# High and low operand halves interleaved per feature tile: new SBUF layout for the activations and token sums, buffers re-placed to fit, matmul term order changed

A Trainium2 kernel in raw Bass, reviewed for correctness before it was run.

## The reference

~~~python
import math
import jax, jax.numpy as jnp
from jax import lax
import numpy as np
D_MODEL = 1024
BATCH = 1
SEQ = 512
DEPTH = 1
DEC_BATCH = 8
DEC_SEQ = 8
PAST_LEN = 4096
PAGE_SIZE = 128
EPS = 1e-6
D_FF = ((8 * D_MODEL // 3 + 127) // 128) * 128
GLA_WIDTH = D_MODEL // 2
GLA_HEADS = 4
GLA_DV = GLA_WIDTH // GLA_HEADS
GLA_DK = GLA_DV // 2
GLA_QK_WIDTH = GLA_HEADS * GLA_DK
GLA_GATE_RANK = 16
GLA_TAU = 16.0
GLA_CHUNK = 16
S5_WIDTH = D_MODEL - GLA_WIDTH
S5_P = 16
S5_GROUPS = S5_WIDTH // S5_P
S5_N = 64
S5_DT_MIN = 0.001
S5_DT_MAX = 0.1
MIX_WIDTH = GLA_WIDTH + S5_WIDTH
CROSS_HEADS = 4
CROSS_DH = D_MODEL // CROSS_HEADS
MEM_LEN = 256
IN_SIZES = (GLA_QK_WIDTH, GLA_QK_WIDTH, GLA_WIDTH, GLA_GATE_RANK, GLA_WIDTH, S5_WIDTH)
IN_WIDTH = sum(IN_SIZES)
SPLIT_POINTS = tuple(int(s) for s in np.cumsum(IN_SIZES)[:-1])
kernel_name = "hymba_gla_s5_macaron_decode_step"
def rms_norm(x, g):
    xf = x.astype(jnp.float32)
    y = xf * lax.rsqrt(jnp.mean(xf * xf, axis=-1, keepdims=True) + EPS)
    return (y * g.astype(jnp.float32)).astype(x.dtype)
def swiglu(x, w_gu, w_down):
    g, u = jnp.split(x @ w_gu, 2, axis=-1)
    return (jax.nn.silu(g) * u) @ w_down
def gla_recurrence(q, k, v, log_a, s0):
    bsz, t, h, _ = q.shape
    dv = v.shape[-1]
    n_chunks = -(-t // GLA_CHUNK)
    pad = n_chunks * GLA_CHUNK - t
    def to_chunks(a):
        a = jnp.pad(a, ((0, 0), (0, pad), (0, 0), (0, 0)))
        return a.reshape(bsz, n_chunks, GLA_CHUNK, h, a.shape[-1]).transpose(1, 0, 3, 2, 4)
    qc, kc, vc, lc = to_chunks(q), to_chunks(k), to_chunks(v), to_chunks(log_a)
    bc = jnp.cumsum(lc, axis=3)
    causal = jnp.tril(jnp.ones((GLA_CHUNK, GLA_CHUNK), dtype=bool))[:, :, None]
    def step(s, inp):
        qi, ki, vi, bi = inp
        o_inter = jnp.einsum('bhtd,bhde->bhte', qi * jnp.exp(bi), s)
        rel = bi[:, :, :, None, :] - bi[:, :, None, :, :]
        decay = jnp.exp(jnp.where(causal, rel, -jnp.inf))
        scores = jnp.einsum('bhtd,bhsd,bhtsd->bhts', qi, ki, decay)
        o_intra = jnp.einsum('bhts,bhse->bhte', scores, vi)
        b_last = bi[:, :, -1:, :]
        s_new = jnp.exp(b_last[:, :, 0, :])[..., None] * s + jnp.einsum(
            'bhsd,bhse->bhde', ki * jnp.exp(b_last - bi), vi)
        return s_new, o_inter + o_intra
    s_final, o = lax.scan(step, s0, (qc, kc, vc, bc))
    o = o.transpose(1, 0, 3, 2, 4).reshape(bsz, n_chunks * GLA_CHUNK, h, dv)[:, :t]
    return o, s_final
def s5_discretise(lambda_re, lambda_im, log_dt, b_re, b_im):
    lr = lambda_re.astype(jnp.float32)
    li = lambda_im.astype(jnp.float32)
    dt = jnp.exp(log_dt.astype(jnp.float32))[:, None]
    mag = jnp.exp(dt * lr)
    ab_re = mag * jnp.cos(dt * li)
    ab_im = mag * jnp.sin(dt * li)
    den = lr * lr + li * li
    coef_re = ((ab_re - 1.0) * lr + ab_im * li) / den
    coef_im = (ab_im * lr - (ab_re - 1.0) * li) / den
    br = b_re.astype(jnp.float32)
    bi = b_im.astype(jnp.float32)
    bb_re = coef_re[..., None] * br - coef_im[..., None] * bi
    bb_im = coef_re[..., None] * bi + coef_im[..., None] * br
    return ab_re, ab_im, bb_re, bb_im
def complex_affine_combine(e1, e2):
    a1r, a1i, b1r, b1i = e1
    a2r, a2i, b2r, b2i = e2
    return (a2r * a1r - a2i * a1i,
            a2r * a1i + a2i * a1r,
            a2r * b1r - a2i * b1i + b2r,
            a2r * b1i + a2i * b1r + b2i)
def s5_mixer(u, x0_re, x0_im, lambda_re, lambda_im, log_dt, b_re, b_im, c_re, c_im, d_skip, w_glu, b_glu):
    ab_re, ab_im, bb_re, bb_im = s5_discretise(lambda_re, lambda_im, log_dt, b_re, b_im)
    bu_re = jnp.einsum('btgp,gnp->btgn', u, bb_re)
    bu_im = jnp.einsum('btgp,gnp->btgn', u, bb_im)
    first_re = bu_re[:, :1] + (ab_re * x0_re - ab_im * x0_im)[:, None]
    first_im = bu_im[:, :1] + (ab_re * x0_im + ab_im * x0_re)[:, None]
    bu_re = jnp.concatenate([first_re, bu_re[:, 1:]], axis=1)
    bu_im = jnp.concatenate([first_im, bu_im[:, 1:]], axis=1)
    a_re = jnp.broadcast_to(ab_re, bu_re.shape)
    a_im = jnp.broadcast_to(ab_im, bu_im.shape)
    _, _, xr, xi = lax.associative_scan(complex_affine_combine, (a_re, a_im, bu_re, bu_im), axis=1)
    y = (jnp.einsum('btgn,gpn->btgp', xr, c_re.astype(jnp.float32))
         - jnp.einsum('btgn,gpn->btgp', xi, c_im.astype(jnp.float32))
         + d_skip.astype(jnp.float32) * u)
    z = jax.nn.gelu(y)
    out = z * jax.nn.sigmoid(jnp.einsum('btgp,gpq->btgq', z, w_glu.astype(jnp.float32))
                             + b_glu.astype(jnp.float32))
    return out, xr[:, -1], xi[:, -1]
def memory_kv(mem, g_mem, w_ckv):
    bsz = mem.shape[0]
    k, v = jnp.split(rms_norm(mem, g_mem) @ w_ckv, 2, axis=-1)
    return (k.reshape(bsz, MEM_LEN, CROSS_HEADS, CROSS_DH),
            v.reshape(bsz, MEM_LEN, CROSS_HEADS, CROSS_DH))
def cross_attend(xn, mem_k, mem_v, w_cq, w_co):
    bsz, t, _ = xn.shape
    q = (xn @ w_cq).reshape(bsz, t, CROSS_HEADS, CROSS_DH)
    s = jnp.einsum('bthd,bmhd->bhtm', q, mem_k).astype(jnp.float32) * (CROSS_DH ** -0.5)
    p = jax.nn.softmax(s, axis=-1).astype(mem_v.dtype)
    o = jnp.einsum('bhtm,bmhd->bthd', p, mem_v).reshape(bsz, t, D_MODEL)
    return o @ w_co
def trunk_layer(x, s_gla0, s5_re0, s5_im0, mem_k, mem_v, w):
    bsz, t, _ = x.shape
    f32 = jnp.float32
    h = x + 0.5 * swiglu(rms_norm(x, w['g_ffn1']), w['w_ffn1_gu'], w['w_ffn1_down'])
    u = rms_norm(h, w['g_mix'])
    q, k, v, zg, r, us5 = jnp.split(u @ w['w_in'], SPLIT_POINTS, axis=-1)
    q = q.reshape(bsz, t, GLA_HEADS, GLA_DK).astype(f32) * (GLA_DK ** -0.5)
    k = k.reshape(bsz, t, GLA_HEADS, GLA_DK).astype(f32)
    v = v.reshape(bsz, t, GLA_HEADS, GLA_DV).astype(f32)
    log_a = jax.nn.log_sigmoid(zg.astype(f32) @ w['w_gla_gate'].astype(f32)
                               + w['b_gla_gate'].astype(f32)) / GLA_TAU
    log_a = log_a.reshape(bsz, t, GLA_HEADS, GLA_DK)
    o, s_gla = gla_recurrence(q, k, v, log_a, s_gla0.astype(f32))
    o = rms_norm(o, w['g_gla_out']) * jax.nn.silu(r.reshape(bsz, t, GLA_HEADS, GLA_DV).astype(f32))
    o_s5, s5_re, s5_im = s5_mixer(
        us5.reshape(bsz, t, S5_GROUPS, S5_P).astype(f32), s5_re0.astype(f32), s5_im0.astype(f32),
        w['s5_lambda_re'], w['s5_lambda_im'], w['s5_log_dt'], w['s5_b_re'], w['s5_b_im'],
        w['s5_c_re'], w['s5_c_im'], w['s5_d'], w['s5_w_glu'], w['s5_b_glu'])
    mix = jnp.concatenate([o.reshape(bsz, t, GLA_WIDTH), o_s5.reshape(bsz, t, S5_WIDTH)], axis=-1)
    h = h + mix.astype(x.dtype) @ w['w_out']
    h = h + cross_attend(rms_norm(h, w['g_cross']), mem_k, mem_v, w['w_cq'], w['w_co'])
    h = h + 0.5 * swiglu(rms_norm(h, w['g_ffn2']), w['w_ffn2_gu'], w['w_ffn2_down'])
    return h, s_gla, s5_re, s5_im
def setup_inputs(seed: int = 0) -> dict:
    key = jax.random.key(seed)
    ks = iter(jax.random.split(key, 48))
    f32 = jnp.float32
    def nrm(shape, scale):
        return jax.random.normal(next(ks), shape, f32) * scale
    def gain(shape):
        return jnp.ones(shape, f32) + nrm(shape, 0.02)
    L = DEPTH
    inp = {}
    inp['x_prompt'] = nrm((BATCH, SEQ, D_MODEL), 1.0)
    inp['x_sample'] = nrm((DEC_BATCH, DEC_SEQ, D_MODEL), 1.0)
    inp['state_gla'] = nrm((L, DEC_BATCH, GLA_HEADS, GLA_DK, GLA_DV), 1.0)
    inp['state_s5_re'] = nrm((L, DEC_BATCH, S5_GROUPS, S5_N), 0.1)
    inp['state_s5_im'] = nrm((L, DEC_BATCH, S5_GROUPS, S5_N), 0.1)
    inp['cache_mem_k'] = nrm((L, DEC_BATCH, MEM_LEN, CROSS_HEADS, CROSS_DH), 1.0)
    inp['cache_mem_v'] = nrm((L, DEC_BATCH, MEM_LEN, CROSS_HEADS, CROSS_DH), 1.0)
    inp['mem_prompt'] = nrm((BATCH, MEM_LEN, D_MODEL), 1.0)
    inp['g_ffn1'] = gain((L, D_MODEL))
    inp['w_ffn1_gu'] = nrm((L, D_MODEL, 2 * D_FF), D_MODEL ** -0.5)
    inp['w_ffn1_down'] = nrm((L, D_FF, D_MODEL), D_FF ** -0.5)
    inp['g_mix'] = gain((L, D_MODEL))
    inp['w_in'] = nrm((L, D_MODEL, IN_WIDTH), D_MODEL ** -0.5)
    inp['w_gla_gate'] = nrm((L, GLA_GATE_RANK, GLA_QK_WIDTH), GLA_GATE_RANK ** -0.5)
    inp['b_gla_gate'] = nrm((L, GLA_QK_WIDTH), 0.1)
    inp['g_gla_out'] = gain((L, GLA_DV))
    inp['s5_lambda_re'] = -0.5 + nrm((L, S5_GROUPS, S5_N), 0.01)
    inp['s5_lambda_im'] = (math.pi * jnp.broadcast_to(jnp.arange(S5_N, dtype=f32), (L, S5_GROUPS, S5_N))
                           + nrm((L, S5_GROUPS, S5_N), 0.01))
    inp['s5_log_dt'] = jax.random.uniform(next(ks), (L, S5_GROUPS), f32,
                                          math.log(S5_DT_MIN), math.log(S5_DT_MAX))
    inp['s5_b_re'] = nrm((L, S5_GROUPS, S5_N, S5_P), (2.0 * S5_P) ** -0.5)
    inp['s5_b_im'] = nrm((L, S5_GROUPS, S5_N, S5_P), (2.0 * S5_P) ** -0.5)
    inp['s5_c_re'] = nrm((L, S5_GROUPS, S5_P, S5_N), (2.0 * S5_N) ** -0.5)
    inp['s5_c_im'] = nrm((L, S5_GROUPS, S5_P, S5_N), (2.0 * S5_N) ** -0.5)
    inp['s5_d'] = nrm((L, S5_GROUPS, S5_P), 1.0)
    inp['s5_w_glu'] = nrm((L, S5_GROUPS, S5_P, S5_P), S5_P ** -0.5)
    inp['s5_b_glu'] = nrm((L, S5_GROUPS, S5_P), 0.1)
    inp['w_out'] = nrm((L, MIX_WIDTH, D_MODEL), MIX_WIDTH ** -0.5)
    inp['g_cross'] = gain((L, D_MODEL))
    inp['g_mem'] = gain((L, D_MODEL))
    inp['w_cq'] = nrm((L, D_MODEL, D_MODEL), D_MODEL ** -0.5)
    inp['w_ckv'] = nrm((L, D_MODEL, 2 * D_MODEL), D_MODEL ** -0.5)
    inp['w_co'] = nrm((L, D_MODEL, D_MODEL), D_MODEL ** -0.5)
    inp['g_ffn2'] = gain((L, D_MODEL))
    inp['w_ffn2_gu'] = nrm((L, D_MODEL, 2 * D_FF), D_MODEL ** -0.5)
    inp['w_ffn2_down'] = nrm((L, D_FF, D_MODEL), D_FF ** -0.5)
    inp['g_final'] = gain((D_MODEL,))
    return inp
def reference(x_prompt, x_sample, state_gla, state_s5_re, state_s5_im, cache_mem_k, cache_mem_v,
              mem_prompt, g_ffn1, w_ffn1_gu, w_ffn1_down, g_mix, w_in, w_gla_gate, b_gla_gate,
              g_gla_out, s5_lambda_re, s5_lambda_im, s5_log_dt, s5_b_re, s5_b_im, s5_c_re, s5_c_im,
              s5_d, s5_w_glu, s5_b_glu, w_out, g_cross, g_mem, w_cq, w_ckv, w_co, g_ffn2,
              w_ffn2_gu, w_ffn2_down, g_final):
    bp = x_prompt.shape[0]
    f32 = jnp.float32
    hp, hs = x_prompt, x_sample
    gla_p, re_p, im_p, mk_p, mv_p = [], [], [], [], []
    gla_s, re_s, im_s = [], [], []
    for l in range(DEPTH):
        w = {
            'g_ffn1': g_ffn1[l], 'w_ffn1_gu': w_ffn1_gu[l], 'w_ffn1_down': w_ffn1_down[l],
            'g_mix': g_mix[l], 'w_in': w_in[l], 'w_gla_gate': w_gla_gate[l], 'b_gla_gate': b_gla_gate[l],
            'g_gla_out': g_gla_out[l], 's5_lambda_re': s5_lambda_re[l], 's5_lambda_im': s5_lambda_im[l],
            's5_log_dt': s5_log_dt[l], 's5_b_re': s5_b_re[l], 's5_b_im': s5_b_im[l],
            's5_c_re': s5_c_re[l], 's5_c_im': s5_c_im[l], 's5_d': s5_d[l], 's5_w_glu': s5_w_glu[l],
            's5_b_glu': s5_b_glu[l], 'w_out': w_out[l], 'g_cross': g_cross[l], 'w_cq': w_cq[l],
            'w_co': w_co[l], 'g_ffn2': g_ffn2[l], 'w_ffn2_gu': w_ffn2_gu[l], 'w_ffn2_down': w_ffn2_down[l],
        }
        mk, mv = memory_kv(mem_prompt, g_mem[l], w_ckv[l])
        hp, sg, sr, si = trunk_layer(
            hp,
            jnp.zeros((bp, GLA_HEADS, GLA_DK, GLA_DV), f32),
            jnp.zeros((bp, S5_GROUPS, S5_N), f32),
            jnp.zeros((bp, S5_GROUPS, S5_N), f32),
            mk, mv, w)
        gla_p.append(sg); re_p.append(sr); im_p.append(si); mk_p.append(mk); mv_p.append(mv)
        hs, sg, sr, si = trunk_layer(hs, state_gla[l], state_s5_re[l], state_s5_im[l],
                                     cache_mem_k[l], cache_mem_v[l], w)
        gla_s.append(sg); re_s.append(sr); im_s.append(si)
    y_prompt = rms_norm(hp, g_final)
    y_sample = rms_norm(hs, g_final)
    return (y_prompt, y_sample,
            jnp.stack(gla_p), jnp.stack(re_p), jnp.stack(im_p), jnp.stack(mk_p), jnp.stack(mv_p),
            jnp.stack(gla_s), jnp.stack(re_s), jnp.stack(im_s))
_drawn_inputs = setup_inputs
def setup_inputs(seed=0):
    import zlib
    import numpy as np
    out = dict(_drawn_inputs(seed))
    spreads = {}
    factors = {'g_ffn1': 5.317,
     'g_gla_out': 36.258,
     's5_lambda_re': 63.246,
     's5_c_re': 28.823,
     's5_c_im': 27.763,
     's5_b_glu': 89.583,
     'g_cross': 31.514,
     'g_mem': 7.47,
     'g_ffn2': 7.599,
     'g_final': 25.48,
     's5_w_glu': 3.209}
    for name, (base, spread) in spreads.items():
        noise = np.random.default_rng([zlib.crc32(name.encode()), seed]).standard_normal(out[name].shape)
        drawn = base * np.exp(spread * noise) if base else spread * noise
        out[name] = __import__('jax').numpy.asarray(drawn.astype(out[name].dtype))
    for name, factor in factors.items():
        out[name] = (out[name] * factor).astype(out[name].dtype)
    return out
~~~

## The kernel before

This version passed the check below.

Parts that the change does not touch are left out, as marked.

~~~python
import math
from contextlib import ExitStack
import concourse.bass as bass
from concourse import mybir
F32 = mybir.dt.float32
F32R = mybir.dt.float32r
I32 = mybir.dt.int32
ALU = mybir.AluOpType
ACT = mybir.ActivationFunctionType
AX = mybir.AxisListType.X
P = 128
D = 1024
KD = D // P
TP, NB, BT = 512, 8, 8
TS = NB * BT
T = TP + TS
TH = T // 2
NT = (T + P - 1) // P
F = 2816
FT = F // P
FGROUPS = (8, 8, 6)
EPS = 1e-6
H, DK, DV, RANK = 4, 64, 128, 16
TAU = 16.0
CH = 64
LEVELS = (1, 2, 4, 8, 16, 32)
NCH = TP // CH
# ... lines 28 to 31 left out
M = 256
CD = 256
TWO_PI = 6.283185307179586
PI_A, PI_B = 6.28125, 0.0019350051879882812
PI_C = TWO_PI - PI_A - PI_B
LN2_HI, LN2_LO = 0.693359375, -2.12194440054690581e-4
ROUND = 12582912.0
MW = 10752
C_ID, C_SCAN, C_MASK, C_CHUNK, C_BATCH = 0, P, P + T, P + T + 7 * CH, P + T + 7 * CH + C5P
C_END = C_BATCH + NB
G_FFN1, G_MIX, G_CROSS, G_FFN2, G_FINAL, G_MEM = range(6)
def hymba_kernel(nc, A, O, consts):
    with ExitStack() as ctx:
        def sb(name, shape, dt=F32):
            return ctx.enter_context(nc.sbuf_tensor(name, shape, dt))
        def alias(name, floats, dt=F32):
            with nc.sbuf_tensor(name, [P, floats], dt) as t:
                return t
        sems = {}
        def S(name):
            if name not in sems:
                sems[name] = ctx.enter_context(nc.semaphore(name))
            return sems[name]
        cst = sb("cst", [P, C_END])
        ident = cst[:, C_ID:C_ID + P]
        level_mask = cst[:, C_MASK:C_MASK + 7 * CH].bitcast(I32).rearrange("p (l t) -> p l t", l=7)
        chunk_keep = cst[:, C_CHUNK:C_CHUNK + C5P]
        batch_rows = cst[:, C_BATCH:C_BATCH + NB]
        eps = sb("eps", [P, 1])
        mean_d = sb("mean_d", [P, P])
        gains = sb("gains", [P, 6, KD])
        h = sb("h", [P, KD, T])
        Xs = alias("Xs", 2 * KD * T)
        xh = sb("xh", [P, KD, T], F32R)
        xl = sb("xl", [P, KD, T], F32R)
        Hs = alias("Hs", 2 * KD * T)
        yh = sb("yh", [P, KD, T], F32R)
        yl = sb("yl", [P, KD, T], F32R)
        raw = sb("raw", [P, 4, KD * P])
        one = sb("one", [P, 1])
        wh = sb("wh", [P, 2, KD * P], F32R)
        wl = sb("wl", [P, 2, KD * P], F32R)
        acc = sb("acc", [P, NT * P])
        sq = sb("sq", [P, 2, T])
        R = sb("R", [P, T])
        gua = sb("gua", [P, 3, T])
        gs, us, act = (gua[:, i, :] for i in range(3))
        mst = sb("mst", [P, 24])
        ARr = alias("ARr", 16 * T + MW, F32R)
        AR = sb("AR", [P, 16 * T + MW])
        PR = AR[:, 0:16 * T].rearrange("p (f t) -> p f t", t=T)
        MM = AR[:, 16 * T:16 * T + MW]
        def view(base, at, *dims):
            n = 1
            for d in dims:
                n *= d
            v = base[:, at:at + n]
            if len(dims) == 1:
# ... lines 90 to 93 left out
        PS = ctx.enter_context(nc.psum_tensor("PS", [P, 8, 512], F32))
# ... lines 95 to 105 left out
        QP = view(Hs, 0, 2, T)
        KS = PR[:, 6:8, :]
        TOT = {1: zb, 2: gs.rearrange("p (f n) -> p f n", f=2), 4: view(MM, 10384, 2, T // 4), 8: view(MM, 8896, 2, T // 8),
               16: view(MM, 10672, 2, TP // 16), 32: view(MM, 9040, 2, TP // 32), 64: view(MM, 10736, 2, NCH)}
        vtok = view(MM, 4608, NT, H * DV)
        zg = gs[:]
        zt = sq[:]
        wgate = view(MM, 8896, H * DK)
        GATE_ROWS = (0, 32, 64, 112)
        bgate = view(MM, 9152, 2)
        ggla = view(MM, 9154, 1)
        wzg = view(MM, 9168, KD, RANK)
        Sall = view(Xs, 0, 2, NCH + 1, DV)
        S0 = view(Xs, 2304, 2, NB, DV)
        o_tok = view(Xs, 4352, 18, DV)
        ktok = view(Xs, 6912, NT, 2 * P)
        kem = view(Xs, 8192, NB, 2, DK)
        QM = view(MM, 9168, 2, NB, TS)
        SCp = view(MM, 7168, H, 4, CH)
        SCs = view(MM, 8192, 2, CH)
        osq = view(Hs, 4608, 18, DV)
        oss, oms, oroot, otmp = (view(MM, 10304 + 20 * i, 18) for i in range(4))
        og = view(AR, 4 * T, H, T)
        CA = view(MM, 0, G, L5 + 1, P5)
        tc = view(MM, 4608, G, C5P)
        sg = view(MM, 6656, G, C5P)
        sm = view(cst, C_SCAN, 15, G)
        x0 = view(MM, 9776, NB, G)
        s1 = view(MM, 10032, NB, G)
        bglu = view(MM, 10288, 4)
        Win = view(Hs, 0, G, P)
        TT = view(Hs, 4096, G, P)
        bU, bV, BV, Bb = (view(AR, 512 * i, G, P5) for i in range(4))
        cU, cV = (view(AR, 2048 + 512 * i, G, P5) for i in range(2))
        pr, pi = (view(AR, 3072 + 288 * i, G, L5 + 1) for i in range(2))
        prr, pir = (view(AR, 3648 + 256 * i, G, L5) for i in range(2))
        x0s = view(AR, 4160, NB, G)
        dd = AR[0:P5, 4416:4416 + G]
        prep = AR[:, 4448:5120]
        WT = view(AR, 5120, G, L5, P5)
        Kt = AR[0:P5, 5120:9216].rearrange("p (g j) -> p g j", g=G)
        ktmp = AR[0:P5, 0:G * P5].rearrange("p (g q) -> p g q", g=G)
        nat = view(MM, 5120, 4, P)
        nat2 = view(MM, 5632, 4, P)
        gnat = nat2[0:6 * KD, 2, :]
        x0n = view(MM, 6144, 2, P)
        x0sn = view(MM, 6400, 2, P)
        u2 = view(AR, 0, G, C5)
        UT = AR[0:C5, 8 * T:8 * T + 4096].rearrange("p (g s q) -> p g s q", g=G, s=L5)
        zin = view(Hs, 0, G, C5P)
        zz = view(Hs, 2048, G, C5P)
        dw_buf = [view(Hs, 8192 + 512 * i, 448) for i in range(2)]
        Y2 = Hs[0:C5, 0:4096].rearrange("p (t j) -> p t j", t=L5)
        XS = view(AR, 12 * T, G, C5)
        keep5 = view(AR, 12 * T, G, C5P)
        wglu = view(Hs, 8704, 4, P)
        zT = view(Hs, 4608, 4, T)
        sig, sog = (view(MM, 1280, T), us), (gs, act)
        s1o = view(MM, 8448, 3, P)
        Snew = view(AR, 4 * T, 2, NB, DV)
        KVT = view(MM, 0, 16, M)
        KVN = view(MM, 4096, 2, 2 * D)
        VT = view(MM, 2048, 2, D)
        V_BANK = ((0, 2), (1, 2))
        mh = view(ARr, 8 * T, KD, M)
        ml = view(ARr, 0, KD, M)
        mnat = view(MM, 2048, 2, D)
        msq = view(MM, 0, D)
        mdiag = view(MM, 1024, 2, P)
        qT = PR[:, 0:8, :]
        PT = view(AR, 8 * T, H, 2, TP)
        KB = [view(Hs, 2048 * i, 2, D) for i in range(4)]
        KB += [view(Xs, 4096, 2, D), view(Xs, 6144, 2, D), KB[0], KB[1]]
        VB = [KB[2], KB[3], KB[4], KB[5], view(MM, 0, 2, D), view(MM, 2048, 2, D), view(AR, 2048, 2, D), KB[4]]
        KBT = [[view(Hs, 8192, 2, M), view(Hs, 8704, 2, M), view(AR, 8704, 2, M), view(MM, 10240, 2, M)],
               [view(Xs, 2048 + 512 * i, 2, M) for i in range(4)]]
        pp = view(Xs, 0, H, M)
        att = view(Xs, 1024, 16)
        os = view(Xs, 1040, 2, M)
        attd = view(Xs, 1552, 16)
        ppd = view(Xs, 8192, 2, M)
        qz = view(MM, 8192, KD, NB, 4 * BT)
        PTz = view(AR, 0, 2, H, NB, 4 * BT)
        ROWS = dict(prompt=(1, 2, 4, 5), decode=(3, 6))
        EXPS = dict(prompt=(4, 8, 13, 17), decode=(9, 18))
        TURNS = dict(prompt=(1, 2, 3, 5), decode=(4, 6))
        HK, PLAIN = KD // 2, {(1, 0): 4, (2, 0): 1, (1, 2): FGROUPS[2]}
        xg = view(MM, 7168, HK, T)
        tok_h, tok_l = view(ARr, 0, HK, 4, TH), view(ARr, 8 * T, HK, 4, TH)
        tok_hf, tok_f = tok_h.bitcast(F32), view(AR, 8 * T, HK, 4, TH)
        kept = [view(acc, 0, 2, TH), view(cst, C_SCAN + 15 * G, 2, TH)]
        sum3 = view(MM, 10240, HK, P)
        sums124 = bank(4, 3, HK * P)
        e1, e2, e4, e5 = (sq[:, i // 2, i % 2 * TH:i % 2 * TH + TH] for i in range(4))
        A11, A12, S1, S2, S4, A22, S3 = range(7)
        def operand(v, j, low):
            if j >= A22:
                return (xl if low else xh)[:, 0:HK, TH + P * (j - A22):TH + P * (j - A22 + 1)]
            return view(ARr, 16 * T + 1024 * (5 * (v % 2) + j) + 512 * low, HK, P)
        def operands(v, j, n, low):
            return view(ARr, 16 * T + 1024 * (5 * (v % 2) + j), n, 1024)[:, :, 512 * low:512 * low + 512]
        yy = PR[:, 0:8, :]
        YB = (4, 6, 0, 2, 4)
        LEAVE = (1, 3, 2, 4, 0)
        yo = view(MM, 0, NT, D)
        yst = view(MM, NT * D, 3, NT)
        xsq = gua.rearrange("p i t -> p (i t)")[:, 0:D]
        xdiag = sq[:, 0, :]
# ... lines 214 to 244 left out
        FIRST_UNIT = [0]
# ... lines 246 to 248 left out
        SECOND = (1, FIRST_FFN2, FIRST_FFN2 + 1)
# ... lines 250 to 279 left out
        POINT = {name: i + 1 for names in (
            ("c_mm", "x0_mm", "kt_mm", "zg_mm", "z_mm", "s1_mm", "kvs_mm"),
            ("bb_ok", "tables_ok", "q_ok", "keep_ok", "ptz_zero"),
            ("ktd_ok", "wzg_ok", "zg_ok", "scan_ok", "s1_ok", "sp_ok", "s1o_ok", "qp_ok", "qm_ok", "oms_ok"))
            for i, name in enumerate(names)}
        def level_count(r):
            return 3 * r if r <= 4 else 12 + 2 * (r - 4)
        block = ctx.enter_context(nc.Block())
        class Mark:
            def __init__(self, eng):
                self.eng, self.n = eng, {}
            def __call__(self, ins, name, by=1):
                ins.then_inc(S(name), by)
                self.n[name] = self.n.get(name, 0) + by
                self.eng.wait_ge(S(name), self.n[name])
        def chunk(t, k):
            return t[:, bass.ds(k, 1), :].rearrange("p a t -> p (a t)")
        @block.sync
        def _(e):
            def load_x(k):
                e.dma_start(xin[:, 0:4, k * P:(k + 2) * P],
                            A["x_prompt"][0, :, k * P:(k + 2) * P].rearrange("(n p) d -> p n d", p=P)).then_inc(kb_in[k // 2], 16)
            def parameters(i):
                with nc.allow_non_contiguous_dma(reason="16-column rows of w_in, small parameters"):
                    if i == 1:
                        for a in range(2):
                            e.dma_start(nat2[0:G, 0, a * 64:(a + 1) * 64], A["s5_lambda_re"][0]).then_inc(S("d_s5"), 16)
                            e.dma_start(nat2[0:G, 1, a * 64:(a + 1) * 64], A["s5_lambda_im"][0]).then_inc(S("d_s5"), 16)
                        e.dma_start(sm[:, 0, :], A["s5_log_dt"].broadcast_to([P, G])).then_inc(S("d_s5"), 16)
                    if 2 <= i <= 3:
                        a = i - 2
                        part = A[("s5_b_re", "s5_b_im")[a]][0].rearrange("g n p -> n g p")
# ... lines 312 to 415 left out
            for m, j in enumerate(LEAVE):
# ... lines 417 to 420 left out
                else:
                    e.dma_start(O["y_s"].rearrange("b t d -> (b t) d"), yo[0:TS, 4, :]).then_inc(y_out, 16)
            e.wait_ge(y_out, 16 * NT)
        @block.gpsimd
        def _(e):
            e.memset(mean_d[:], 1.0 / D).then_inc(s_const, 1)
            e.memset(eps[:], EPS).then_inc(s_const, 1)
            e.memset(one[:], 1.0).then_inc(s_const, 1)
            e.memset(acc[:, T:], 0.0).then_inc(s_const, 1)
            e.memset(mst[:], 1.0).then_inc(s_const, 1)
            def sums(m):
                if m > 1:
                    e.wait_ge(acc_ready, 8 * (m - 1))
                e.wait_ge(ss, m)
                e.memset(acc[:, 0:T], 0.0).then_inc(acc_zero, 1)
                e.wait_ge(acc_zero, m)
                for k in range(KD - 1 if m == 4 else KD):
                    e.wait_ge(sq_ready, 8 * (m - 1) + k + 1)
                    if 8 * (m - 1) + k:
                        e.wait_ge(acc_ready, 8 * (m - 1) + k)
                    e.tensor_tensor(acc[:, 0:T], acc[:, 0:T], sq[:, k % 2, :], ALU.add).then_inc(acc_ready, 1)
            mark = Mark(e)
            TTT, TSC = e.tensor_tensor, e.tensor_scalar
# ... lines 444 to 617 left out
        @block.tensor
        def _(e):
            mark = Mark(e)
            def mm(out, lhsT, rhs, start=True, stop=True, **kw):
                return e.matmul(out, lhsT, rhs, start=start, stop=stop, **kw)
            def dense(n, par, K, xa, xb, width=TH, parts=2, ready=None, inside=None, each=None, ahead=False):
                e.wait_ge(w_lo, seq(n) + 3)
                if not ahead:
                    e.wait_ge(ps_free, seq(n) + 1)
                b0 = 6 if ahead else 2 * par
                last = None
                for i in range(K):
                    k = i
                    if ready:
                        e.wait_ge(ready[0], ready[1] + i + 1)
                    for wi, (w, x) in enumerate(((wh, xa), (wh, xb), (wl, xa))):
                        for j in range(parts):
                            last = mm(bank(b0 + j, width), w[:, par, k * P:(k + 1) * P],
                                      x[:, k, j * width:(j + 1) * width],
                                      start=(i == 0 and wi == 0), stop=(i == K - 1 and wi == 2))
                    if inside and i == inside[1]:
                        inside[0]()
                    if each:
                        each(i)
                last.then_inc(mm_done, 1)
            def dense_group(gi, xa, xb, ready=None, in_first=None, **kw):
                g = groups[gi]
                first = 0
                if ready or in_first:
                    first = 2
                    dense(g["n0"], 0, g["K"], xa, xb, ready=ready, inside=in_first and (in_first, KD - 3), **kw)
                    dense(g["n0"] + 1, 1, g["K"], xa, xb, **kw)
                for i in range(first, g["n"]):
                    dense(g["n0"] + i, i % 2, g["K"], xa, xb, **kw)
# ... lines 652 to 654 left out
            def rms(m):
# ... lines 656 to 658 left out
                e.wait_ge(acc_ready, 8 * m)
                mean_squares(acc, mean_d, 4).then_inc(ss, 1)
            def spread_roots():
                for j in range(NT):
# ... lines 663 to 706 left out
                for r in range(8):
                    if r >= 2:
                        e.wait_ge(S(("win_a", "s5_v")[r % 2]), r // 2)
                    for j in range(4):
                        last = e.transpose(bank(4 + r % 2, P, at=j * P), WT[:, 4 * r + j, :, :].rearrange("p s q -> p (s q)"), ident)
                    last.then_inc(S("win_mm"), 1)
                    if r == 1:
                        for i in range(8):
                            for q in range(4):
                                g = 8 * q + i
                                last = mm(PS[32 * q:32 * q + P5, 6 + i // 4, (i % 4) * P:(i % 4 + 1) * P], Bb[:, g, :],
                                          CA[:, g, 0:L5, :].rearrange("p j q -> p (j q)"), skip_group_check=True)
                        last.then_inc(S("pe_points"), 1)
            def product(v, j, b, x_h, x_l, begins=True):
                for k in range(HK):
                    for wi, (low, x) in enumerate(((0, x_h), (0, x_l), (1, x_h))):
                        last = mm(bank(b, TH), operand(v, j, low)[:, k, :], x[:, k, :], start=begins and k == 0 and wi == 0,
                                  stop=k == HK - 1 and wi == 2, skip_group_check=True)
                last.then_inc(S("pr_done"), 1)
            def unit(v):
                n, first, U = units[v], v in FIRST_UNIT, u_bank(v)
                lo, hi, lo_t, hi_t = slice(0, HK), slice(HK, KD), slice(0, TH), slice(TH, T)
                base = HK if v >= FIRST_FFN2 else 0
                e.wait_ge(S("lo_a"), 2 * v + 1)
                if v == 0:
                    e.wait_ge(S("prep_in"), 4)
                if first:
                    e.wait_ge(ps_free, seq(n) + 1)
                if v >= 2:
                    e.wait_ge(S("c_ok"), 2 * v - 2)
                product(v, A11, U, xh[:, lo, lo_t], xl[:, lo, lo_t])
                if first:
                    if v:
# ... lines 740 to 878 left out
            def glu(f):
                if f == 0:
                    e.wait_ge(S("zt_ok"), L5 // 2)
                    e.wait_ge(S("zt_a"), L5 // 2)
                    e.wait_ge(S("glu_in"), 16 * 9)
                    e.wait_ge(S("vtok_ok"), NT)
                if f >= 2:
                    e.wait_ge(S("sig_ok"), f - 1)
# ... lines 887 to 927 left out
            TURN_K = (6, 7, 1, 3, 6)
# ... lines 929 to 973 left out
            def chunk_states(f):
                e.wait_ge(S("ktok_ok"), NT)
                if f == 0:
                    e.wait_ge(S("lev_ok"), level_count(4))
# ... lines 978 to 1078 left out
                else:
                    memory_values(n0 + i, i)
                gated(i)
            n0 = groups[W_OUT]["n0"]
            MIXED = (4, 5, 6, 7, 0, 2, 1, 3)
            def mix_part(b, i0, i1):
                n = n0 + b
                if i0 == 0:
                    e.wait_ge(w_lo, seq(n) + 3)
                    e.wait_ge(ps_free, seq(n) + 1)
                    if b == 0:
                        e.wait_ge(S("v_ok"), 3)
                for i in range(i0, i1):
                    k = MIXED[i]
                    e.wait_ge(S("mix_ok"), i + 1)
                    for wi, (w, x) in enumerate(((wh, yh), (wh, yl), (wl, yh))):
                        for j in range(2):
                            last = mm(bank(2 * b + j, TH), w[:, b, k * P:(k + 1) * P], x[:, k, j * TH:(j + 1) * TH],
                                      start=(i == 0 and wi == 0), stop=(i == KD - 1 and wi == 2))
                if i1 == KD:
                    last.then_inc(mm_done, 1)
            mix_part(0, 0, 4)
            turn_decode_output()
            turn_outputs(0)
            turn_outputs(1)
            e.wait_ge(S("og_ok"), 1)
            mix_part(1, 0, 4)
            mix_part(0, 4, KD)
            sample_products()
            mix_part(1, 4, KD)
            for i in range(2, KD):
                dense(n0 + i, i % 2, KD, yh, yl)
            def turn_kv(r):
                if r >= 4:
# ... lines 1113 to 1280 left out
        def _(e):
            mark = Mark(e)
            def conv(n):
                if n >= len(blocks) or n in sevens:
                    return
                K = blocks[n][0]["K"]
                e.wait_ge(raw_in[n % 4], 16 * (n // 4 + 1))
                e.wait_ge(mm_done, seq(n) + 1)
                e.activation(wh[:, n % 2, 0:K * P], raw[:, n % 4, 0:K * P], ACT.Copy).then_inc(w_hi, 1)
            def group(gi, body, hook=None):
                g = groups[gi]
# ... lines 1292 to 1301 left out
            def norm_in(m, i, par):
# ... lines 1303 to 1307 left out
                if m < 4:
                    e.activation(chunk(xh, k), chunk(h, k), ACT.Copy,
                                 scale=gains[:, gain_of[m], bass.ds(k, 1)]).then_inc(x_hi, 1)
                e.activation(sq[:, par, :], chunk(h, k), ACT.Square).then_inc(sq_ready, 1)
                if m == 4 and k < KD - 1:
                    e.activation(chunk(yy, k), chunk(h, k), ACT.Copy,
                                 scale=gains[:, G_FINAL, bass.ds(k, 1)]).then_inc(S("yy_ok"), 1)
            def rms(m):
                if m == 3:
# ... lines 1317 to 1345 left out
            def tokens_high(k, base=0):
                kk = k % HK
                if k < HK:
                    e.wait_ge(S("t_sum"), base + kk + 1)
                    e.activation(tok_h[:, kk, 0, :], tok_f[:, kk, 0, :], ACT.Copy).then_inc(S("t_hi"), 1)
                else:
                    e.wait_ge(S("t_sum"), base + HK + 3 * kk + 3)
                    e.activation(tok_h[:, kk, 1:4, :], tok_f[:, kk, 1:4, :], ACT.Copy).then_inc(S("t_hi"), 1)
            def keep(v, done, out, b, **kw):
                e.wait_ge(S("pr_done"), 7 * v + done)
                e.activation(out, bank(b, TH), ACT.Copy, **kw).then_inc(S("e_ok"), 1)
            def unit(v):
                high_last(v)
# ... lines 1359 to 1373 left out
            def hidden_high(v):
                e.wait_ge(hid, before(v) + 1)
                e.activation(yh[:, tile_of(v), :], us[:], ACT.Copy).then_inc(hid_hi, 1)
            def hidden(i, n, par, g):
                if par == 0:
                    e.wait_ge(g_scaled, i + (g["f0"] + 1))
                    e.activation(act[:], gs[:], ACT.Silu).then_inc(g_act, 1)
                else:
                    e.wait_ge(hid, i + (g["f0"] + 1))
                    e.activation(chunk(yh, i), us[:], ACT.Copy).then_inc(hid_hi, 1)
            def second_half_high():
                e.wait_ge(S("kept_ok"), 2)
                for i in range(2):
                    e.activation(xh[:, 2 * i:2 * i + 2, TH:T], kept[i], ACT.Copy).then_inc(S("kept_ok"), 1)
            def seven_group(i):
                for v in range(FIRST_UNIT[i], FIRST_UNIT[i + 1]):
# ... lines 1390 to 1411 left out
            def first_norm(m):
# ... lines 1413 to 1415 left out
                for j in (3, 4):
                    row_squares(j)
                e.activation(roots, mst[:, 0:NT], ACT.Sqrt, bias=eps[:], scale=1.0 / D).then_inc(rt, 1)
            e.dma_start(ident, consts[:, C_ID:C_ID + P]).then_inc(S("mem_in"), 16)
            e.dma_start(xin[0:TS, 4, 0:2 * P], A["x_sample"].rearrange("b t d -> (b t) d")[:, 0:2 * P]).then_inc(S("s_x01"), 16)
# ... lines 1421 to 1429 left out
            for k in range(KD):
                xt = bank(2 + 2 * (k % 3), T)
                e.wait_ge(S("x_tr"), k + 1)
                e.activation(xh[:, k, :], xt, ACT.Copy, scale=gains[:, G_FFN1, k:k + 1]).then_inc(x_hi, 1)
                if k % 2 == 0:
                    e.activation(h[:, k, :], xt, ACT.Copy).then_inc(x_ev[0], 1)
# ... lines 1436 to 1452 left out
            for i in range(2):
                e.activation(kept[i], xg[:, 2 * i:2 * i + 2, TH:T], ACT.Copy).then_inc(S("kept_ok"), 1)
            hidden(0, 0, 0, groups[0])
            for k in range(HK):
# ... lines 1457 to 1503 left out
            def beside(b):
# ... lines 1505 to 1539 left out
                elif b == 12:
                    e.wait_ge(S("y_mm"), 8)
                    e.dma_start(mnat, A["mem_prompt"][0].rearrange("(j p) d -> p j d", p=P)).then_inc(S("mem_in"), 16)
                    for s, tiles, part in ((0, (), ()), (2, (0, 1), ()), (4, (2, 3), (0,)), (6, (4,), (1,))):
                        e.wait_ge(S("zt_mm"), s + 1)
                        e.activation(zT[:, :, s::L5], bank(4, 4, C5), ACT.Copy).then_inc(S("zt_a"), 1)
                        for j in tiles:
                            w = H * DV if j < 4 else 2 * DV
                            e.wait_ge(S("vtok_mm"), j + 1)
                            e.activation(vtok[:, j, 0:w], bank(6 + j % 2, w), ACT.Copy).then_inc(S("vtok_ok"), 1)
                        for j in part:
                            e.wait_ge(S("mem_in"), 32)
                            mark(e.activation(msq, mnat[:, j, :], ACT.Square, accum_out=mst[:, j:j + 1]), "act_own")
                    e.activation(mst[:, 2:4], mst[:, 0:2], ACT.Sqrt, bias=eps[:], scale=1.0 / D).then_inc(S("mrt"), 1)
                elif b == 13:
                    def mixed(f):
                        e.wait_ge(S("so_ok"), f + 1)
                        e.activation(yh[:, 4 + f, :], sog[f % 2], ACT.Copy).then_inc(S("mix_hi"), 1)
                    e.wait_ge(S("dve_points"), POINT["sp_ok"])
                    for f in range(4):
# ... lines 1560 to 1584 left out
            def gated(i):
# ... lines 1586 to 1591 left out
                elif i == 8:
                    e.wait_ge(S("ktok_ok"), NT)
                    for b in range(NB):
                        last = e.activation(kem[:, b, :, :], ktok[:, 4, 0:P].rearrange("p (f k) -> p f k", f=2), ACT.Copy, scale=batch_rows[:, b:b + 1])
                    last.then_inc(S("kem_ok"), 1)
                elif i == 11:
                    for m, B in enumerate((4, 0, 2, 1, 3)):
                        part = slice(4 * B, min(4 * B + 4, 18))
                        e.wait_ge(S("o_mm"), m + 1)
                        e.activation(osq[:, part, :], bank(3 if B == 4 else 4 + B, part.stop - part.start, DV), ACT.Square).then_inc(S("osq_ok"), 1)
                    mark(e.activation(mst[:, 5:6], eps[:], ACT.Sqrt), "act_own")
                elif i == 12:
                    e.wait_ge(S("dve_points"), POINT["oms_ok"])
                    e.activation(oroot, oms, ACT.Sqrt, bias=eps[:]).then_inc(S("ort"), 1)
                elif i in (14, 15):
                    for m in range(2 * i - 28, 2 * i - 26):
                        hd = (0, 2, 1, 3)[m]
                        e.wait_ge(S("og_ok"), m + 2)
                        e.activation(yh[:, hd, :], og[:, hd, :], ACT.Copy).then_inc(S("mix_hi"), 1)
            n0 = groups[KV]["n0"]
            e.wait_ge(ps_free, seq(n0) + 2)
# ... lines 1613 to 1627 left out
                    e.activation(VT[:, 1, 512 * c:512 * (c + 1)], bank(V_BANK[c][1], 512), ACT.Copy).then_inc(S("v_ok"), 1)
                    e.wait_ge(S("v_ok"), 2 * c + 2)
                    e.sem_inc(ps_free, 1)
                else:
                    conv(n0 + i + 2)
                    e.wait_ge(mm_done, seq(n0 + i) + 3)
                    e.sem_inc(ps_free, 1)
                if i < 14:
                    gated(i)
            gated(14)
            gated(15)
            def norm2(i, n, par):
                k = 2 * i + par
                if k == 0:
                    e.wait_ge(gla_out, 32)
                if k == 4:
                    e.wait_ge(S("snew_ok"), 2 * NB)
                    for f in range(2):
                        e.dma_start(O["gla_s"][0, :, 2 * f:2 * f + 2].rearrange("b q d e -> (q d) b e"),
                                    Snew[:, f, :, :]).then_inc(gla_out, 16)
                e.wait_ge(ps_free, seq(n) + 3)
                norm_in(2, i, par)
            group(W_OUT, norm2)
            def keep_memory(i, n, par):
                if n == groups[W_Q]["n0"]:
                    for j in range(2):
                        e.activation(KVN[:, j, D:2 * D], VT[:, j, :], ACT.Copy).then_inc(S("v_nat"), 1)
                if n == groups[W_Q]["n0"] + 3:
                    e.wait_ge(S("nat_ok"), 4)
                    e.wait_ge(S("v_nat"), 2)
                    for j in range(2):
# ... lines 1659 to 1680 left out
            def values_high(f):
                if f == 0:
                    e.wait_ge(S("pvs_mm"), 4)
                e.wait_ge(S("pv_mm"), f + 1)
                e.activation(yh[:, f, 0:TP], bank(4 + f % 2, TP), ACT.Copy).then_inc(S("pv_hi"), 1)
            e.wait_ge(gla_out, 64)
            keep_keys(0)
# ... lines 1688 to 1732 left out
            e.wait_ge(ss, 5)
            e.activation(yst[:, 0, :], bank(1, NT), ACT.Sqrt, bias=eps[:]).then_inc(rt, 1)
            e.wait_ge(S("yst_ok"), 1)
            for m, j in enumerate(LEAVE):
# ... lines 1737 to 1742 left out
        def _(e):
            mark = Mark(e)
            TTT, TSC, STT, CP = e.tensor_tensor, e.tensor_scalar, e.scalar_tensor_tensor, e.tensor_copy
# ... lines 1746 to 1750 left out
            def conv(n):
                if n >= len(blocks) or n in sevens:
                    return
                K = blocks[n][0]["K"]
                e.wait_ge(w_hi, seq(n) + 1)
                TTT(wl[:, n % 2, 0:K * P], raw[:, n % 4, 0:K * P], wh[:, n % 2, 0:K * P].bitcast(F32), ALU.subtract).then_inc(w_lo, 1)
            def group(gi, body, hook=None, after=None):
                g = groups[gi]
# ... lines 1759 to 1791 left out
            def rms(m):
                if m == 0:
                    e.wait_ge(S("xsq_ok"), NT)
                    own(TSC(row_means, mst[:, 0:NT], 1.0 / D, None, ALU.mult))
                    e.wait_ge(rt, 1)
# ... lines 1797 to 1848 left out
            def tokens_low(k, base=0):
                kk = k % HK
                e.wait_ge(S("t_hi"), base + k + 1)
                if k < HK:
                    TTT(tok_l[:, kk, 0, :], tok_f[:, kk, 0, :], tok_hf[:, kk, 0, :], ALU.subtract).then_inc(S("t1_lo"), 1)
                else:
                    TTT(tok_l[:, kk, 1:4, :], tok_f[:, kk, 1:4, :], tok_hf[:, kk, 1:4, :], ALU.subtract).then_inc(S("t_lo"), 1)
            def token_sums(k, which=G_FFN1):
                kk, gain = k % HK, gains[:, which, k:k + 1]
                if k == HK:
                    mark.n["t_sum"] = HK if which == G_FFN1 else 5 * HK
                if k < HK:
                    e.wait_ge(S("xg_ok"), k + (1 if which == G_FFN1 else HK + 1))
                    TTT(tok_f[:, k, 0, :], xg[:, k, 0:TH], xg[:, k, TH:T], ALU.subtract).then_inc(S("t_sum"), 1)
                else:
                    mark(STT(tok_f[:, kk, 1, :], h[:, k, TH:T], gain, xg[:, kk, TH:T], ALU.mult, ALU.subtract), "t_sum")
                    mark(STT(tok_f[:, kk, 2, :], tok_f[:, kk, 1, :], -1.0, xg[:, kk, 0:TH], ALU.mult, ALU.subtract), "t_sum")
                    STT(tok_f[:, kk, 3, :], h[:, k, 0:TH], gain, tok_f[:, kk, 2, :], ALU.mult, ALU.add).then_inc(S("t_sum"), 1)
                    mark.n["t_sum"] += 1
            def finish(v):
                e.wait_ge(S("pr_done"), 7 * v + 7)
                e.wait_ge(S("e_ok"), 4 * v + 4)
                TTT(two(us[:]), two(sq[:, 1, :]), bank(u_bank(v), TH)[:, None, :].broadcast_to([P, 2, TH]), ALU.subtract).then_inc(S("c_ok"), 1)
                e.wait_ge(S("c_ok"), 2 * v + 2)
                own(TTT(us[:], us[:], R[:], ALU.mult))
                e.wait_ge(g_act, before(v) + 1)
                TTT(us[:], us[:], act[:], ALU.mult).then_inc(hid, 1)
            def hidden_low(v):
                f = tile_of(v)
                e.wait_ge(hid, before(v) + 1)
                e.wait_ge(hid_hi, before(v) + 1)
                TTT(yl[:, f, :], us[:], yh[:, f, :].bitcast(F32), ALU.subtract).then_inc(hid_lo, 1)
            def unit(v):
                nxt, going = after(v), v not in FIRST_UNIT
# ... lines 1883 to 1917 left out
            def second_half_low():
                e.wait_ge(S("kept_ok"), 4)
                for i in range(2):
                    TTT(xl[:, 2 * i:2 * i + 2, TH:T], kept[i], xh[:, 2 * i:2 * i + 2, TH:T].bitcast(F32), ALU.subtract).then_inc(S("kept_ok"), 1)
            def plain_low(i, n, par, g):
                if par:
                    e.wait_ge(hid, i + (g["f0"] + 1))
                    e.wait_ge(hid_hi, i + (g["f0"] + 1))
                    TTT(chunk(yl, i), us[:], chunk(yh, i).bitcast(F32), ALU.subtract).then_inc(hid_lo, 1)
            def seven_group(i, within=None):
                for v in range(FIRST_UNIT[i], FIRST_UNIT[i + 1]):
# ... lines 1929 to 2159 left out
            def advance(r):
                hs = LEVELS[r - 1]
                TL = T if hs <= 4 else TP
# ... lines 2163 to 2216 left out
            def split_mix(m):
                hd = (0, 2, 1, 3)[m]
                e.wait_ge(S("mix_hi"), 5 + m)
                TTT(yl[:, hd, :], og[:, hd, :], yh[:, hd, :].bitcast(F32), ALU.subtract).then_inc(S("mix_ok"), 1)
            def gated_outputs(hh):
                if hh == 0:
# ... lines 2223 to 2262 left out
            gated(15)
            def sample_states(k):
                e.wait_ge(S("pe_points"), POINT["kvs_mm"])
                f, b0 = k // 2, (k % 2) * 4
                for b in range(b0, b0 + 4):
                    STT(Snew[:, f, b, :], S0[:, f, b, :], TOT[8][:, f, TP // BT + b:TP // BT + b + 1],
                        PS[:, 4 + 2 * f + b // 4, (b % 4) * DV:(b % 4 + 1) * DV], ALU.mult, ALU.add).then_inc(S("snew_ok"), 1)
            n0 = groups[W_OUT]["n0"]
            for i in range(KD):
                n = n0 + i
                e.wait_ge(mm_done, seq(n) + 3)
                if i == 0:
                    e.wait_ge(ps_free, seq(n) + 2)
                STT(two(h[:, i, :]), halves(2 * (n % 2)), 1.0, two(h[:, i, :]), ALU.mult, ALU.add).then_inc(ps_free, 1)
                conv(n + 2)
                if i < 4:
                    sample_states(i)
                e.wait_ge(ps_free, seq(n) + 3)
                norm_in(2, i // 2, i % 2)
            def proj(f0):
                def body(i, n, par):
                    f = i * 2 + (f0 + par)
                    TTT(two(chunk(PR, f)), halves(2 * par), two(R[:]), ALU.mult).then_inc(ps_free, 1)
                return body
            def keep_memory(i, n, par):
                if n == groups[W_Q]["n0"] + 1:
                    for r in range(4):
                        e.wait_ge(S("nat_mm"), r + 1)
                        mark(CP(KVN[:, r // 2, (r % 2) * 512:(r % 2 + 1) * 512], bank(6 + r % 2, 512)), "nat_ok")
            e.wait_ge(gla_out, 64)
            group(W_Q, proj(0), hook=lambda: rms(2), after=keep_memory)
            def prompt_max(r):
# ... lines 2295 to 2410 left out
_INS = ["x_prompt", "x_sample", "state_gla", "state_s5_re", "state_s5_im", "cache_mem_k", "cache_mem_v", "mem_prompt",
# ... lines 2412 to 2414 left out
_OUTS = [("y_p", (1, TP, D)), ("y_s", (NB, BT, D)), ("gla_p", (1, 1, H, DK, DV)), ("s5_re_p", (1, 1, G, N5)),
# ... lines 2416 to 2429 left out
def kernel(**inputs):
# ... lines 2431 to 2436 left out
    for name in _INS:
        a = _np.ascontiguousarray(inputs[name])
        arrays[f"in_{name}"] = a
        A[name] = nc.dram_tensor(f"in_{name}", a.shape, _mybir.dt.from_np(a.dtype), kind="ExternalInput").ap()
    c = constants()
    arrays["in_constants"] = c
    consts = nc.dram_tensor("in_constants", c.shape, _mybir.dt.float32, kind="ExternalInput").ap()
    for name, shape in _OUTS:
        O[name] = nc.dram_tensor(f"out_{name}", shape, _mybir.dt.float32, kind="ExternalOutput").ap()
# ... lines 2446 to 2449 left out
~~~

## The change

The high and low fp32r halves of each activation tile are to lie side by side, so `xh`/`xl` and `yh`/`yl` become slices of `xx` and `yx`, and the token sums get the same pairing. The three split-precision products are reordered: the low-weight one comes first, and the two that share the high weights still run one after the other. Scratch that lived in the old low half (`zT`, `osq`) moves to places that are free under the new layout. The decode GLA states are finished two blocks earlier, because tile 2 of the next norm now covers their initial states.

~~~diff
--- before.py
+++ after.py
@@ -56,23 +56,23 @@
         ident = cst[:, C_ID:C_ID + P]
         level_mask = cst[:, C_MASK:C_MASK + 7 * CH].bitcast(I32).rearrange("p (l t) -> p l t", l=7)
         chunk_keep = cst[:, C_CHUNK:C_CHUNK + C5P]
         batch_rows = cst[:, C_BATCH:C_BATCH + NB]
-        eps = sb("eps", [P, 1])
         mean_d = sb("mean_d", [P, P])
         gains = sb("gains", [P, 6, KD])
+        eps = sb("eps", [P, 1])
+        one = sb("one", [P, 1])
         h = sb("h", [P, KD, T])
         Xs = alias("Xs", 2 * KD * T)
-        xh = sb("xh", [P, KD, T], F32R)
-        xl = sb("xl", [P, KD, T], F32R)
+        xx = sb("xx", [P, KD, 2, T], F32R)
+        xh, xl = xx[:, :, 0, :], xx[:, :, 1, :]
         Hs = alias("Hs", 2 * KD * T)
-        yh = sb("yh", [P, KD, T], F32R)
-        yl = sb("yl", [P, KD, T], F32R)
+        yx = sb("yx", [P, KD, 2, T], F32R)
+        yh, yl = yx[:, :, 0, :], yx[:, :, 1, :]
         raw = sb("raw", [P, 4, KD * P])
-        one = sb("one", [P, 1])
+        acc = sb("acc", [P, NT * P])
         wh = sb("wh", [P, 2, KD * P], F32R)
         wl = sb("wl", [P, 2, KD * P], F32R)
-        acc = sb("acc", [P, NT * P])
         sq = sb("sq", [P, 2, T])
         R = sb("R", [P, T])
         gua = sb("gua", [P, 3, T])
         gs, us, act = (gua[:, i, :] for i in range(3))
@@ -122,9 +122,9 @@
         kem = view(Xs, 8192, NB, 2, DK)
         QM = view(MM, 9168, 2, NB, TS)
         SCp = view(MM, 7168, H, 4, CH)
         SCs = view(MM, 8192, 2, CH)
-        osq = view(Hs, 4608, 18, DV)
+        osq = view(Hs, 2 * T, 18, DV)
         oss, oms, oroot, otmp = (view(MM, 10304 + 20 * i, 18) for i in range(4))
         og = view(AR, 4 * T, H, T)
         CA = view(MM, 0, G, L5 + 1, P5)
         tc = view(MM, 4608, G, C5P)
@@ -158,9 +158,9 @@
         Y2 = Hs[0:C5, 0:4096].rearrange("p (t j) -> p t j", t=L5)
         XS = view(AR, 12 * T, G, C5)
         keep5 = view(AR, 12 * T, G, C5P)
         wglu = view(Hs, 8704, 4, P)
-        zT = view(Hs, 4608, 4, T)
+        zT = view(AR, 0, 4, T)
         sig, sog = (view(MM, 1280, T), us), (gs, act)
         s1o = view(MM, 8448, 3, P)
         Snew = view(AR, 4 * T, 2, NB, DV)
         KVT = view(MM, 0, 16, M)
@@ -190,10 +190,10 @@
         EXPS = dict(prompt=(4, 8, 13, 17), decode=(9, 18))
         TURNS = dict(prompt=(1, 2, 3, 5), decode=(4, 6))
         HK, PLAIN = KD // 2, {(1, 0): 4, (2, 0): 1, (1, 2): FGROUPS[2]}
         xg = view(MM, 7168, HK, T)
-        tok_h, tok_l = view(ARr, 0, HK, 4, TH), view(ARr, 8 * T, HK, 4, TH)
-        tok_hf, tok_f = tok_h.bitcast(F32), view(AR, 8 * T, HK, 4, TH)
+        tok_h, tok_l = (view(ARr, 0, 4, 2 * HK, TH).rearrange("p i (k s) t -> p k i s t", s=2)[:, :, :, s, :] for s in range(2))
+        tok_hf, tok_f = (view(AR, 0, 4, 2 * HK, TH).rearrange("p i (k s) t -> p k i s t", s=2)[:, :, :, s, :] for s in range(2))
         kept = [view(acc, 0, 2, TH), view(cst, C_SCAN + 15 * G, 2, TH)]
         sum3 = view(MM, 10240, HK, P)
         sums124 = bank(4, 3, HK * P)
         e1, e2, e4, e5 = (sq[:, i // 2, i % 2 * TH:i % 2 * TH + TH] for i in range(4))
@@ -292,9 +292,9 @@
                 ins.then_inc(S(name), by)
                 self.n[name] = self.n.get(name, 0) + by
                 self.eng.wait_ge(S(name), self.n[name])
         def chunk(t, k):
-            return t[:, bass.ds(k, 1), :].rearrange("p a t -> p (a t)")
+            return t[:, k, :]
         @block.sync
         def _(e):
             def load_x(k):
                 e.dma_start(xin[:, 0:4, k * P:(k + 2) * P],
@@ -629,9 +629,9 @@
                 for i in range(K):
                     k = i
                     if ready:
                         e.wait_ge(ready[0], ready[1] + i + 1)
-                    for wi, (w, x) in enumerate(((wh, xa), (wh, xb), (wl, xa))):
+                    for wi, (w, x) in enumerate(((wl, xa), (wh, xa), (wh, xb))):
                         for j in range(parts):
                             last = mm(bank(b0 + j, width), w[:, par, k * P:(k + 1) * P],
                                       x[:, k, j * width:(j + 1) * width],
                                       start=(i == 0 and wi == 0), stop=(i == K - 1 and wi == 2))
@@ -718,9 +718,9 @@
                                           CA[:, g, 0:L5, :].rearrange("p j q -> p (j q)"), skip_group_check=True)
                         last.then_inc(S("pe_points"), 1)
             def product(v, j, b, x_h, x_l, begins=True):
                 for k in range(HK):
-                    for wi, (low, x) in enumerate(((0, x_h), (0, x_l), (1, x_h))):
+                    for wi, (low, x) in enumerate(((1, x_h), (0, x_h), (0, x_l))):
                         last = mm(bank(b, TH), operand(v, j, low)[:, k, :], x[:, k, :], start=begins and k == 0 and wi == 0,
                                   stop=k == HK - 1 and wi == 2, skip_group_check=True)
                 last.then_inc(S("pr_done"), 1)
             def unit(v):
@@ -1090,9 +1090,9 @@
                         e.wait_ge(S("v_ok"), 3)
                 for i in range(i0, i1):
                     k = MIXED[i]
                     e.wait_ge(S("mix_ok"), i + 1)
-                    for wi, (w, x) in enumerate(((wh, yh), (wh, yl), (wl, yh))):
+                    for wi, (w, x) in enumerate(((wl, yh), (wh, yh), (wh, yl))):
                         for j in range(2):
                             last = mm(bank(2 * b + j, TH), w[:, b, k * P:(k + 1) * P], x[:, k, j * TH:(j + 1) * TH],
                                       start=(i == 0 and wi == 0), stop=(i == KD - 1 and wi == 2))
                 if i1 == KD:
@@ -1639,9 +1639,9 @@
             def norm2(i, n, par):
                 k = 2 * i + par
                 if k == 0:
                     e.wait_ge(gla_out, 32)
-                if k == 4:
+                if k == 2:
                     e.wait_ge(S("snew_ok"), 2 * NB)
                     for f in range(2):
                         e.dma_start(O["gla_s"][0, :, 2 * f:2 * f + 2].rearrange("b q d e -> (q d) b e"),
                                     Snew[:, f, :, :]).then_inc(gla_out, 16)
@@ -2274,10 +2274,11 @@
                 if i == 0:
                     e.wait_ge(ps_free, seq(n) + 2)
                 STT(two(h[:, i, :]), halves(2 * (n % 2)), 1.0, two(h[:, i, :]), ALU.mult, ALU.add).then_inc(ps_free, 1)
                 conv(n + 2)
-                if i < 4:
-                    sample_states(i)
+                if i < 2:
+                    sample_states(2 * i)
+                    sample_states(2 * i + 1)
                 e.wait_ge(ps_free, seq(n) + 3)
                 norm_in(2, i // 2, i % 2)
             def proj(f0):
                 def body(i, n, par):
~~~

## The check

The check is the build for the chip, then a run in the instruction-level simulator with its race detector on. The run must end, and the outputs must be finite and agree with the reference within bounds. The ways it can end:

A. it passes
B. a data race: two accesses to the same memory (SBUF, PSUM or DRAM) that nothing orders, a PSUM bank conflict among them
C. a semaphore race: a wait that different increments can meet, or an increment or clear that is not ordered with a wait and can change what the wait sees
D. deadlock or hang: instructions wait on each other for ever, whether the build finds the cycle, the simulator stops, or the run times out
E. NaN or inf turns up in an output or on the way
F. wrong values: finite, but they differ from the reference by more than the check allows
G. a read of memory that was never written or still holds another tile's data, or an access out of bounds
H. the build refuses the kernel: no space, an operand or instruction that the hardware rules do not allow, or a check of the builder such as low-precision accumulation
I. the chip stops the program with an error

## The review, before the run

The main risk is aliasing. `Xs` and `Hs` are flat views over the same 9216 floats as `xx` and `yx`. Tile k used to occupy 576k (high) and 4608+576k (low). It now occupies 1152k to 1152k+1152.

**S0 and Sall under norm 2.** `Sall` is Xs 0..2304, which is now tiles 0 and 1. `S0` is 2304..4352, which is tiles 2 and 3.
- ACT writes tile 0 only after `e.wait_ge(gla_out, 32)`, so the prompt-state DMA has left `Sall`. DVE needs `xh` to form `xl`, so its write follows.
- Tile 2 is the first to touch `S0`, and the wait moved to `if k == 2`. DVE now runs `sample_states` 0..3 in trips 0 and 1. Each call gives 4 increments, so 16 = `2 * NB` is reached in trip 1.
- DVE trip 1 depends on nothing later than ACT's tile 1 and its conversion of block n0+3. The old wait had the same lag (k=4 against trip 3), so there is no cycle.
- `Snew` lies over `og`. `og` was last read before `mm_done` of block 0.
- Banks 4..7 are read earlier than before, while the W_OUT matmuls use banks 0..3. This respects the bank × quadrant rule of the Trainium skill's PSUM page.
- `o_tok`, `ktok` and `kem` (4352..9216) fall under tiles 3..7. ACT passes the `snew_ok` wait first, hence after `kvs_mm`.

**osq.** It is now Hs 1152..3456, tiles 1 and 2. `QP` ends at 1152 and the S5 mix tiles 4..7 start at 4608, so it overlaps neither. `yh[:, 2]` and `yh[:, 1]` are written after `og_ok`, which depends on the roots of the `osq` sums.

**zT.** Its old place would now lie under `yh[:, 4]` and `yh[:, 5]`. It is now AR 0..2304, shared with `u2` and later `ml` (0..2048).
- Against `u2`: ACT waits `y_mm` ≥ 8 first. DVE's share of `zT` comes from transposes that PE issues after the y products.
- Against `ml`: the writing code is not shown. `mrt` is produced at the end of step 12. All `mixed(f)` calls sit in step 13 behind `so_ok`, and `mixed` is local to that branch. The memory transposes should follow `glu` in PE order, so `ml` should come after the last `zT` read. This is the place that deserves the least trust.

**wglu and dw_buf.** `wglu` (8704..9216) lies inside `yl[:, 7]` in both layouts, and that tile is written after the last sigmoid. `dw_buf[0]` now lies under `yh[:, 7]` instead of `yl[:, 6]`. That tile is written after `so_ok` 4, and `wglu` has already replaced `dw_buf[1]` by then.

**Attention.** `values_high` waits `pvs_mm` ≥ 4 before the first `yh` write. If this counts single batches, `VB[4..7]` still lie outside `Hs`. If it counts everything, all are finished. The new layout is safe either way.

**Token sums.** Address is 2304i + 576k + 288s, with total 4·8·288 = 9216 = 16T, the same extent as before. `tok_f` and `tok_l` are both s=1 and `tok_hf` and `tok_h` both s=0, so the in-place subtract still matches. Each product reads all k, so no part was free early under the old order either.

**Matmul order.** `start` still falls on i=0, wi=0 and `stop` on wi=2. The low weights come first, but `w_lo` and `lo_a` are waited for before the loop, so no new dependency arises. The sum changes only by fp32 rounding.

**Build.** The tensors have the same sizes, only in another order. Each alias is still released just before its twin. `chunk` indexes with Python integers. The operands keep dim 0 as the partition, with later steps of at most 2304 elements. `bitcast` was already applied to strided slices.

**Uninitialised reads.** No buffer loses a writer, and `acc`, `eps` and `one` keep their memsets.

A 70%, B 15%, C 1%, D 3%, E 1%, F 5%, G 2%, H 3%, I 0%.

Forecast: A.

## The result

The version read memory that it had not written, or went out of bounds.

~~~text
RuntimeError: Attempt to read data for sbuf tensor AR (id: 25) accessed memory that's potentially conflicting with
  - ARr (line 48, 
~~~

## The repair

A later version passed the same check. Against the failing version:

~~~diff
--- before.py
+++ after.py
@@ -186,19 +186,20 @@
         ppd = view(Xs, 8192, 2, M)
         qz = view(MM, 8192, KD, NB, 4 * BT)
         PTz = view(AR, 0, 2, H, NB, 4 * BT)
         ROWS = dict(prompt=(1, 2, 4, 5), decode=(3, 6))
         EXPS = dict(prompt=(4, 8, 13, 17), decode=(9, 18))
         TURNS = dict(prompt=(1, 2, 3, 5), decode=(4, 6))
         HK, PLAIN = KD // 2, {(1, 0): 4, (2, 0): 1, (1, 2): FGROUPS[2]}
         xg = view(MM, 7168, HK, T)
         tok_h, tok_l = (view(ARr, 0, 4, 2 * HK, TH).rearrange("p i (k s) t -> p k i s t", s=2)[:, :, :, s, :] for s in range(2))
-        tok_hf, tok_f = (view(AR, 0, 4, 2 * HK, TH).rearrange("p i (k s) t -> p k i s t", s=2)[:, :, :, s, :] for s in range(2))
+        tok_hf = tok_h.bitcast(F32)
+        tok_f = view(AR, 0, 4, 2 * HK, TH).rearrange("p i (k s) t -> p k i s t", s=2)[:, :, :, 1, :]
         kept = [view(acc, 0, 2, TH), view(cst, C_SCAN + 15 * G, 2, TH)]
         sum3 = view(MM, 10240, HK, P)
         sums124 = bank(4, 3, HK * P)
         e1, e2, e4, e5 = (sq[:, i // 2, i % 2 * TH:i % 2 * TH + TH] for i in range(4))
         A11, A12, S1, S2, S4, A22, S3 = range(7)
         def operand(v, j, low):
             if j >= A22:
                 return (xl if low else xh)[:, 0:HK, TH + P * (j - A22):TH + P * (j - A22 + 1)]
             return view(ARr, 16 * T + 1024 * (5 * (v % 2) + j) + 512 * low, HK, P)
~~~

## Why

**The fault.** One scratch region has two names: `ARr = alias("ARr", 16 * T + MW, F32R)` and `AR = sb("AR", [P, 16 * T + MW])`. The alias is taken and released just before `AR` is allocated, so both cover the same bytes. To the simulator they are still two tensors, and it can refuse a read through one name of bytes that the other name last wrote.

Before the change, the high half was written as `tok_h`, a view of `ARr`. It was read back through the same tensor: `tok_hf, tok_f = tok_h.bitcast(F32), view(AR, 8 * T, HK, 4, TH)`. The change builds both float views from `AR`:

`tok_hf, tok_f = (view(AR, 0, 4, 2 * HK, TH).rearrange("p i (k s) t -> p k i s t", s=2)[:, :, :, s, :] for s in range(2))`

For `tok_f` this is right, because `token_sums` writes it through `AR`. For `tok_hf` it drops the bitcast and reads through `AR` what was written through `ARr`.

**The order of events for one k below `HK`.**
1. DVE writes `tok_f[:, k, 0, :]` through `AR` at offset 576k+288, and raises `t_sum`.
2. ACT waits for `t_sum` and writes `tok_h[:, kk, 0, :]` through `ARr` at offset 576k. Those bytes now belong to `ARr`. ACT raises `t_hi`.
3. DVE passes `e.wait_ge(S("t_hi"), base + k + 1)` and reads `tok_hf[:, kk, 0, :]` through `AR` at the same offset 576k.

The third step is refused: a read "for sbuf tensor AR (id: 25)" that is "potentially conflicting with" `ARr`. Because of the `t_hi` wait, the `ARr` write comes first if ACT calls `tokens_high` in the order of k (the calls are among the lines left out), so the very first `tokens_low` should meet it. For k from `HK` upwards, the `1:4` parts have the same fault.

**The repair.** The line that cures it is `tok_hf = tok_h.bitcast(F32)`: the reader again names the tensor that wrote the bytes. The other new line, for `tok_f`, selects index 1 of the same view, which is what the generator gave for s=1. It only takes the tuple apart and has no part in the cure.

The repair moves no address, dtype or semaphore. `tok_h` and the old `tok_hf` share the offset 2304i+576k+t. The repair therefore satisfies the ownership rule and does not alter the data flow. The repaired version passed, so the rest of the change (`xx`, `yx`, `zT`, `osq`, the `sample_states` order, the matmul order) is not at fault under this check.

The pass also shows that the rule does not work on bounding ranges. The repaired `tokens_low` still reads `tok_f[:, kk, 1:4, :]` through `AR`. That pattern steps over `tok_h[:, kk, 2, :]` and `tok_h[:, kk, 3, :]`, which `ARr` has just written. Interleaving the two names is allowed; reading the other name's bytes can be refused.

**Not settled.** The message is cut off and names no instruction. That the refused read is the one in `tokens_low` is inferred from the code shown and from the repair, which touches only these views. Lines left out may read `tok_hf` too.

## On a chip

Most likely only the checker objects. `AR` and `ARr` are the same SBUF bytes, both forms read them as fp32 at the same offsets, and the `t_hi` wait orders the ACT write before the DVE read, so the values would be the same. This rests on the code; the failing version was not run on a chip.

## The review in hindsight

The step that went wrong is under "Token sums": "`tok_f` and `tok_l` are both s=1 and `tok_hf` and `tok_h` both s=0, so the in-place subtract still matches." The offsets were checked and are right. That equal offsets are enough was assumed; which tensor each view names was not compared.

The diff itself shows the difference: the removed line has `tok_h.bitcast(F32)` and the added one has `view(AR, ...)`, while `tok_h` is still a view of `ARr`. Other printed lines keep to the same habit, as in `yh[:, f, :].bitcast(F32)` and `xh[:, 2 * i:2 * i + 2, TH:T].bitcast(F32)`. With the simulator refusing bytes that belong to another tensor, that was enough to choose G.

The closing line "No buffer loses a writer" asked only whether bytes are written, not under which name. The place marked as least trusted, `zT` against `ml`, caused no failure: the repaired version keeps that `zT` and passes.

## What to carry to other kernels

When one region carries two tensor names, list for every read the name of the last writer as well as the byte offsets. A view rebuilt from the other name at the same address can be refused by the simulator even though the bytes and the ordering are right. In a layout change, look at each `bitcast` that disappears: it may be what keeps reader and writer on the same tensor. Interleaving the two names within a region was accepted here, where each of the token-sum reads shown touches only bytes its own name last wrote; writes over the other name's bytes, as `tok_l` over `tok_f`, were accepted too.
